# A change to a kernel

A Trainium2 kernel in Tile. Each change is traced through the code before it is run; then its result is given, and at the end why.

## The inputs

From the reference program:

~~~python
D_MODEL = 1024
BATCH = 1
SEQ = 256
DEPTH = 2
DEC_BATCH = 8
DEC_SEQ = 4
PAST_LEN = 2048
PAGE_SIZE = 128
CHUNK = 64
BR_W = D_MODEL // 2
N_BRANCH = 3
M_HEADS = 4
M_HD = BR_W // M_HEADS
M_W = M_HEADS * M_HD
G_HEADS = 4
G_DK = BR_W // (2 * G_HEADS)
G_DV = BR_W // G_HEADS
G_KW = G_HEADS * G_DK
G_VW = G_HEADS * G_DV
G_RANK = 16
G_TAU = 16.0
S_HD = 64
S_HEADS = BR_W // S_HD
S_W = S_HEADS * S_HD
S_GROUPS = 2
S_HG = S_HEADS // S_GROUPS
S_STATE = 64
S_CONV = 4
S_XBC = S_W + 2 * S_GROUPS * S_STATE
P_HEADS = 8
P_NKEYS = 128
P_EXPERTS = P_NKEYS * P_NKEYS
P_QDIM = 256
P_HALF = P_QDIM // 2
P_TOPK = 16
P_BLOCK = 128
DN_ALPHA = (2.0 * DEPTH) ** 0.25
DN_BETA = (8.0 * DEPTH) ** -0.25
EPS = 1e-5
IN_SIZES = (M_W, M_W, M_W, M_W, M_HEADS, M_HEADS,
            G_KW, G_KW, G_VW, G_VW, G_RANK,
            S_W, S_XBC, S_HEADS,
            N_BRANCH * D_MODEL)
IN_W = sum(IN_SIZES)
kernel_name = 'hybrid_mlstm_gla_ssd_peer_step'
~~~

The reference program's inputs, by name, type and shape:

~~~text
x_prompt: float32 [1, 256, 1024]
x_sample: float32 [8, 4, 1024]
state_mlstm_C: float32 [2, 8, 4, 128, 128]
state_mlstm_n: float32 [2, 8, 4, 128]
state_mlstm_m: float32 [2, 8, 4]
state_gla_S: float32 [2, 8, 4, 64, 128]
state_ssm_h: float32 [2, 8, 8, 64, 64]
state_conv: float32 [2, 8, 3, 768]
w_in: float32 [2, 1024, 7968]
m_i_bias: float32 [2, 4]
m_f_bias: float32 [2, 4]
m_norm: float32 [2, 512]
g_a_up: float32 [2, 16, 256]
g_a_bias: float32 [2, 256]
g_norm: float32 [2, 512]
s_conv_w: float32 [2, 4, 768]
s_conv_b: float32 [2, 768]
s_dt_bias: float32 [2, 8]
s_A_log: float32 [2, 8]
s_D: float32 [2, 8]
s_norm: float32 [2, 512]
w_branch: float32 [2, 3, 512, 1024]
w_out: float32 [2, 1024, 1024]
ln1_g: float32 [2, 1024]
ln1_b: float32 [2, 1024]
p_wq: float32 [2, 1024, 2048]
p_keys: float32 [2, 8, 2, 128, 128]
p_u: float32 [2, 16384, 1024]
p_v: float32 [2, 16384, 1024]
ln2_g: float32 [2, 1024]
ln2_b: float32 [2, 1024]
~~~

## The kernel

This version passes the check below. Parts that the changes do not touch are left out, as marked.

~~~python
import math
from contextlib import ExitStack
import concourse.bass as bass
import concourse.tile as tile
from concourse import mybir
F32 = mybir.dt.float32
F32R = mybir.dt.float32r
BF16 = mybir.dt.bfloat16
I32 = mybir.dt.int32
U8 = mybir.dt.uint8
U32 = mybir.dt.uint32
AF = mybir.ActivationFunctionType
OP = mybir.AluOpType
AX = mybir.AxisListType
PSUM = bass.MemoryType.PSUM
DEPTH = 2
T = 288
TP = 256
SEGS = ((0, 128), (128, 128), (256, 32))
NEG = -1.0e30
# ... lines 21 to 26 stand in the diff
                  ("l1g", 8), ("l1b", 8), ("l2g", 8), ("l2b", 8), ("alog", 1)):
    PC[_name] = _n
    _n += _w
NPC = _n
C_SMALL, C_XBC, C_MQ, C_MK, C_MV, C_GQK, C_GV, C_SZ, C_MO, C_GR, C_GATE = 0, 1, 7, 11, 15, 19, 23, 27, 31, 35, 39
NCT = 63
def bc(ap, shape):
    return ap.to_broadcast(shape)
class Kernel:
    def __init__(self, tc, I, O, stop=None, dbg=None):
        self.tc, self.nc, self.I, self.O, self.stop, self.dbg = tc, tc.nc, I, O, stop, dbg
        nc = self.nc
        self.pe, self.ve, self.ac, self.gp, self.sy = nc.tensor, nc.vector, nc.scalar, nc.gpsimd, nc.sync
    def dump(self, name, ap):
        if self.dbg is not None and name in self.dbg:
            self.sy.dma_start(self.dbg[name], ap)
    def ps_pj(self, name):
        return self.psum.tile([128, 512], F32, tag="pj", name=name, bufs=2)
    def ps_rc(self, name):
        return self.psum.tile([128, 512], F32, tag="rc", name=name, bufs=6)
    def build(self):
        tc = self.tc
        with ExitStack() as ctx:
            self.cpool = ctx.enter_context(tc.tile_pool(name="const", bufs=1))
            self.stream = ctx.enter_context(tc.tile_pool(name="stream", bufs=2))
            self.keep = ctx.enter_context(tc.tile_pool(name="keep", bufs=1))
            self.psum = ctx.enter_context(tc.tile_pool(name="psum", bufs=1, space=PSUM))
            with tc.tile_pool(name="ctmp", bufs=1) as self.ctmp:
                self.constants()
            self.xT = self.keep.tile([128, 8, T], F32, name="xT")
            for k in range(8):
                self.sy.dma_start(self.xT[:, k], self.I["x"][:, k])
# ... lines 59 to 63 left out
            for k in range(8):
                self.sy.dma_start(self.O["y"][:, k], self.xT[:, k])
    def constants(self):
        ve, gp = self.ve, self.gp
        def const(shape, dt, name):
            t = self.cpool.tile(shape, dt, name=name)
            setattr(self, name, t)
            return t
        def temp(shape, dt, name):
            return self.ctmp.tile(shape, dt, name=name)
        jp = temp([128, 128], I32, "jp")
        gp.iota(jp, pattern=[[1, 128]], base=0, channel_multiplier=-1)
        ident = const([128, 128], F32, "ident")
# ... lines 77 to 84 stand in the diff
        gp.iota(si, pattern=[[0, 1]], base=0, channel_multiplier=1)
        masks = const([128, 7, 128], U8, "masks")
# ... lines 87 to 90 left out
        for l in range(7):
# ... lines 92 to 94 left out
            ve.tensor_scalar(ta, ti, tf, 1.0, op0=OP.subtract, op1=OP.is_equal)
            ve.tensor_scalar(ti, ti, 1, None, op0=OP.bitwise_and)
            ve.tensor_tensor(masks[:, l], ta, ti, op=OP.mult)
        ve.tensor_scalar(ts, si, 2, None, op0=OP.logical_shift_right)
        ve.tensor_copy(tf, ts)
        bm8 = const([128, 8], F32, "bm8")
        ve.tensor_scalar(bm8, tj[:, :8], tf, None, op0=OP.is_equal)
        ve.tensor_scalar(ti, tj, 2, None, op0=OP.logical_shift_right)
        ve.tensor_scalar(ta, ti, tf, NEG, op0=OP.not_equal, op1=OP.mult)
        negs = const([32, 32], F32, "negs")
        ve.tensor_tensor(negs, ta[:32, :32], negm[:32, :32], op=OP.min)
        selg = const([8, 4, 128], F32, "selg")
# ... lines 107 to 109 left out
        iota = const([128, 128], F32, "iota")
        ve.tensor_copy(iota, tj)
        iota16 = const([128, 16], BF16, "iota16")
# ... lines 113 to 115 left out
        ve.tensor_scalar(aident, ident, ALPHA, None, op0=OP.mult)
        sel32 = const([128, 32], F32, "sel32")
        ve.tensor_copy(tf, si)
        ve.tensor_scalar(ta, tj, tf, None, op0=OP.subtract)
        ve.tensor_copy(ti, ta)
        ve.tensor_scalar(ti, ti, 31, None, op0=OP.bitwise_and)
# ... lines 122 to 126 left out
        for x, val in ((rm, 0.0), (rb, -3.0e38)):
# ... lines 128 to 131 left out
        self.ve.tensor_tensor(lo, r, hi.bitcast(F32), op=OP.subtract)
    def weights(self, src):
        r = self.stream.tile([128, 8, 128], F32, tag="raw", name="raw", bufs=3)
        self.sy.dma_start(r, src)
        hi = self.stream.tile([128, 8, 128], F32R, tag="hi", name="hi", bufs=2)
# ... lines 137 to 139 left out
    def mm3(self, ps, pairs):
        n = len(pairs)
        for k, (wh, wl, xh, xl) in enumerate(pairs):
            self.pe.matmul(ps, wh, xh, start=(k == 0), stop=False)
            self.pe.matmul(ps, wh, xl, start=False, stop=False)
            self.pe.matmul(ps, wl, xh, start=False, stop=(k == n - 1))
    def proj(self, src, name):
        hi, lo = self.weights(src)
        ps = self.ps_pj(name)[:, :T]
        self.mm3(ps, [(hi[:, k], lo[:, k], self.xh[:, k], self.xl[:, k]) for k in range(8)])
        return ps
    def win(self, j):
        return self.proj(self.I["win"][self.L, j], f"pz{j}")
    def pc(self, name, i=0, lo=0, hi=128):
        return self.par[lo:hi, PC[name] + i:PC[name] + i + 1]
    def layer(self):
        tc, L, I = self.tc, self.L, self.I
        self.par = self.keep.tile([128, NPC], F32, tag="par", name="par")
        self.sy.dma_start(self.par, I["par"][L])
        self.xh = self.keep.tile([128, 8, T], F32R, tag="xh", name="xh")
        self.xl = self.keep.tile([128, 8, T], F32R, tag="xl", name="xl")
        for k in range(8):
            self.split(self.xT[:, k], self.xh[:, k], self.xl[:, k])
        with tc.tile_pool(name="mix", bufs=1) as self.mx:
            self.mixers()
        if self.stop == ("mix", L):
# ... lines 166 to 176 stand in the diff
        ve, ac, sy, pe, L, I, O = self.ve, self.ac, self.sy, self.pe, self.L, self.I, self.O
        mx = self.mx
        ps = self.win(C_SMALL)
        z0 = self.row("z0", 128)
        ac.activation(z0, ps, AF.Identity, bias=self.pc("zb"))
        u0 = self.row("u0", 128)
        ac.activation(u0, z0, AF.Abs)
        ac.activation(u0, u0, AF.Exp, scale=-1.0)
        ac.activation(u0, u0, AF.Ln, bias=1.0)
        self.li = self.row("li", 4)
        ve.tensor_copy(self.li, z0[0:4])
        self.lf = self.row("lf", 4)
        ve.scalar_tensor_tensor(self.lf, z0[32:36], 0.0, u0[32:36], op0=OP.min, op1=OP.subtract)
        self.dt = self.row("dt", 8)
        ve.scalar_tensor_tensor(self.dt, z0[64:72], 0.0, u0[64:72], op0=OP.max, op1=OP.add)
        self.ga = self.row("ga", 16)
# ... lines 193 to 195 left out
        self.gla()
        self.merge()
# ... lines 198 to 219 stand in the diff
            ex = self.row("cvx", 128)
# ... lines 221 to 229 stand in the diff
        dt = self.dt
        acol = mx.tile([8, 1], F32, tag="acol", name="acol")
        ac.activation(acol, self.pc("alog", 0, 0, 8), AF.Exp)
        rs = mx.tile([128, T], F32, tag="rs", name="rs")
        ve.memset(rs, 0.0)
        ve.tensor_copy(rs[0:8], dt)
        da = self.row("da", 8)
        ve.tensor_scalar(da, dt, acol, -1.0, op0=OP.mult, op1=OP.mult)
        lam = self.row("lam", 8)
        ve.tensor_tensor_scan(lam, self.rm[:8], da, 0.0, op0=OP.mult, op1=OP.add)
        ve.tensor_scalar(rs[32:40], lam, -1.0, None, op0=OP.mult)
        dl = self.row("dl", 8)
        for c0, c in ((0, 128), (TP, 4)):
            c1 = TP if c0 == 0 else T
            v = lam[:, c0:c1].rearrange("p (n t) -> p n t", t=c)
            ve.tensor_tensor(dl[:, c0:c1].rearrange("p (n t) -> p n t", t=c),
                             bc(v[:, :, c - 1:c], [8, (c1 - c0) // c, c]), v, op=OP.subtract)
        ac.activation(rs[64:72], dl, AF.Exp)
        hS = [self.st4(f"hS{i}", [128, 4, 4, 64]) for i in range(2)]
# ... lines 249 to 251 left out
        ys = self.z4("ys")
        for sg, (c0, n) in enumerate(SEGS):
            cols = slice(c0, c0 + n)
            smp = sg == 2
            pt = self.ps_rc("pt")
            pe.transpose(pt[:n, :128], rs[:, cols], self.ident)
            col = mx.tile([128, 128], F32, tag="col", name="col", bufs=2)
            ve.tensor_copy(col[:n], pt[:n, :128])
# ... lines 260 to 262 left out
            xdt = self.w2("xdt")
            ve.tensor_tensor(xdt[:n].rearrange("p (h d) -> p h d", d=64),
                             px[:n].rearrange("p (h d) -> p h d", d=64),
                             bc(col[:n, 0:8].unsqueeze(2), [n, 8, 64]), op=OP.mult)
            xw = self.w2("xw")
            ve.tensor_tensor(xw[:n].rearrange("p (h d) -> p h d", d=64),
                             xdt[:n].rearrange("p (h d) -> p h d", d=64),
                             bc(col[:n, 64:72].unsqueeze(2), [n, 8, 64]), op=OP.mult)
            pb = self.ps_rc("pb")
            pe.transpose(pb[:n, :128], act2[:, 0, cols], self.ident)
            if smp:
                bt = mx.tile([32, 8, 128], F32, tag="vm", name="bt", bufs=2)
                ve.tensor_tensor(bt, bc(pb[:n, None, :128], [n, 8, 128]),
                                 bc(self.bm8[:n].unsqueeze(2), [n, 8, 128]), op=OP.mult)
            else:
                bt = mx.tile([128, 128], F32, tag="bt", name="bt", bufs=2)
                ac.activation(bt[:n], pb[:n, :128], AF.Copy)
            pcb = [self.ps_rc(f"pcb{g}")[:, :n] for g in range(2)]
# ... lines 281 to 287 stand in the diff
                    pe.matmul(pd[:n, h4], bc(self.ident[:8, g * 4 + h4:g * 4 + h4 + 1], [8, n]), lam[:, cols], start=True, stop=False)
# ... lines 289 to 296 stand in the diff
                    pe.matmul(pl[:, h4], self.selg[:, h4], lam[:, cols], start=True, stop=True)
                el = self.w2("el")[:, :4 * n].rearrange("p (h t) -> p h t", t=n)
                ac.activation(el, pl, AF.Exp)
                ch = self.w2("ch")[:, :4 * n].rearrange("p (h t) -> p h t", t=n)
                ve.tensor_tensor(ch, el, bc(act2[:, None, 1, cols], [128, 4, n]), op=OP.mult)
            py = [self.ps_rc(f"py{g}")[:, :2 * n].rearrange("p (i t) -> p i t", t=n) for g in range(2)]
            for i in range(4):
                g = i // 2
                for h2 in range(2):
# ... lines 306 to 312 stand in the diff
                                  start=False, stop=True, skip_group_check=True)
                    elif sg == 2:
                        for b in range(8):
                            pe.matmul(po[:, 4 * b:4 * b + 4], hS[b // 4][g * 64:(g + 1) * 64, b % 4, h4],
                                      ch[g * 64:(g + 1) * 64, h4, 4 * b:4 * b + 4],
                                      start=False, stop=True, skip_group_check=True)
            for i in range(4):
                ve.scalar_tensor_tensor(ys[:, i, cols], act4[:, i, cols], self.pc("sd", i), py[i // 2][:, i % 2],
                                        op0=OP.mult, op1=OP.add)
            if not smp:
# ... lines 323 to 326 left out
                if sg == 0:
                    ac.activation(hP, ph, AF.Copy)
                else:
                    ve.tensor_tensor(hP, hP, bc(el[:, :, n - 1:n], [128, 4, 64]), op=OP.mult)
                    ve.tensor_tensor(hP, hP, ph, op=OP.add)
# ... lines 332 to 348 left out
    def mlstm(self):
        ve, ac, sy, pe, L, I, O, mx = self.ve, self.ac, self.sy, self.pe, self.L, self.I, self.O, self.mx
# ... lines 351 to 361 left out
        ve.tensor_tensor(c, li, b, op=OP.subtract)
# ... lines 363 to 366 left out
        ve.tensor_tensor_scan(M, self.rb, c, 0.0, op0=OP.add, op1=OP.max)
# ... lines 368 to 376 left out
        ve.tensor_tensor(m, b, M, op=OP.add)
        nM = self.row("nM", 4)
        ve.tensor_scalar(nM, M, -1.0, None, op0=OP.mult)
        ex = mx.tile([4, 2 * T + 10], F32, tag="ex", name="ex")
# ... lines 381 to 400 left out
        for base, dst, scale in ((C_MQ, q, 128 ** -0.5), (C_MK, k, 1.0), (C_MV, v, 1.0)):
# ... lines 402 to 406 left out
        for sg, (c0, n) in enumerate(SEGS):
            cols = slice(c0, c0 + n)
            smp = sg == 2
            N4 = 4 * n
            r4 = lambda a: a[:, :N4].rearrange("p (h t) -> p h t", t=n)
            pt = self.ps_rc("pt")
            pe.transpose(pt[:n, :128], rs[:, cols], self.ident)
            col = mx.tile([128, 128], F32, tag="col", name="col", bufs=2)
# ... lines 415 to 424 left out
            pk = self.ps_rc("pk")
# ... lines 426 to 429 left out
            pd = r4(self.ps_rc("pd"))
# ... lines 431 to 446 left out
            if sg:
                pe_ = r4(self.ps_rc("pein"))
                for h in range(4):
                    pe.matmul(pe_[:, h], bc(self.ident[:4, h:h + 1], [4, 128]), ex[:, cols], start=True, stop=True)
                qe = r4(self.w2("qe"))
                ve.tensor_tensor(qe, q[:, :, cols], pe_, op=OP.mult)
                qn = r4(self.w2("qn"))
                if smp:
# ... lines 455 to 460 left out
            for h in range(4):
                pe.matmul(pn[:, h], vt[:n, h * 128:(h + 1) * 128], St[:n, h], start=True, stop=(sg == 0),
                          skip_group_check=True)
                if sg == 1:
                    pe.matmul(pn[:, h], CP[:, h], qe[:, h], start=False, stop=True, skip_group_check=True)
                elif sg == 2:
# ... lines 467 to 471 left out
            pe.matmul(pdn, self.ones[:n], Sf[:n], start=True, stop=(sg == 0))
            if sg:
                pe.matmul(pdn, self.ones, qn.rearrange("p h t -> p (h t)"), start=False, stop=True)
            denf = den.rearrange("p h t -> p (h t)")
            ac.activation(sqd := self.w2("dabs")[:, :N4], pdn, AF.Abs)
            ve.tensor_tensor(denf, sqd, denf, op=OP.max)
            hr = self.w2("hr")[:, :N4]
# ... lines 479 to 492 stand in the diff
                for h in range(4):
                    pe.matmul(pc_[:, h], kt[:n, h * 128:(h + 1) * 128], wv[:n, h * 128:(h + 1) * 128],
# ... lines 495 to 498 left out
                if sg == 0:
                    ac.activation(CP, pc_, AF.Copy)
                    ac.activation(nP, pn_, AF.Copy)
                else:
                    ve.tensor_tensor(CP, CP, bc(ec[:, :, 1:2], [128, 4, 128]), op=OP.mult)
                    ve.tensor_tensor(CP, CP, pc_, op=OP.add)
                    ve.tensor_tensor(nP, nP, ec[:, :, 1], op=OP.mult)
                    ve.tensor_tensor(nP, nP, pn_, op=OP.add)
                    sy.dma_start(O["pC"][L], CP)
                    sy.dma_start(O["pn"][L], nP)
            else:
# ... lines 510 to 512 left out
                for h in range(4):
                    vm = mx.tile([32, 8, 128], F32, tag="vm", name="vm", bufs=2)
# ... lines 515 to 517 left out
                    for bh in range(2):
                        pc_ = self.ps_rc("pc_").rearrange("p (b d) -> p b d", d=128)
                        pe.matmul(pc_, kt[:32, h * 128:(h + 1) * 128], vm[:, 4 * bh:4 * bh + 4], start=True, stop=True)
                        ve.tensor_tensor(CS[h][:, 4 * bh:4 * bh + 4], CS[h][:, 4 * bh:4 * bh + 4], pc_, op=OP.add)
# ... lines 522 to 529 left out
    def gla(self):
        ve, ac, sy, pe, L, I, O, mx = self.ve, self.ac, self.sy, self.pe, self.L, self.I, self.O, self.mx
# ... lines 532 to 538 left out
        for hp in range(2):
            ps = self.ps_rc("pla")[:, :T]
# ... lines 541 to 558 left out
        att.append(mx.tile([32, 4, 32], F32, tag="att2", name="att2"))
# ... lines 560 to 566 left out
        for sg, (c0, n) in enumerate(SEGS):
# ... lines 568 to 589 left out
        ac.activation(QE, lam, AF.Exp, scale=TAU)
# ... lines 591 to 594 left out
        ve.tensor_tensor(QE, QE, q, op=OP.mult)
# ... lines 596 to 598 left out
        ac.activation(KE, KE, AF.Exp, scale=TAU)
        ve.tensor_tensor(KE, KE, k, op=OP.mult)
        SP = mx.tile([128, 2, 128], F32, tag="SP", name="SP")
        hg = self.z4("hg")
        for sg, (c0, n) in enumerate(SEGS):
            cols = slice(c0, c0 + n)
            smp = sg == 2
# ... lines 606 to 609 left out
            vt = self.w2("vt")
            ac.activation(vt[:n], pv[:n], AF.Copy)
            pk = self.ps_rc("pk")
            for hp in range(2):
                pe.transpose(pk[:n, hp * 128:(hp + 1) * 128], KE[:, hp, cols], self.ident)
            kt = self.w2("kt")
            ac.activation(kt[:n, :256], pk[:n, :256], AF.Copy)
            po2 = [self.ps_rc(f"po{h2}")[:, :2 * n].rearrange("p (h t) -> p h t", t=n) for h2 in range(2)]
            for h in range(4):
                r, hp = slice(64 * (h % 2), 64 * (h % 2) + 64), h // 2
                po = po2[h % 2][:, hp]
                pe.matmul(po, vt[:n, h * 128:(h + 1) * 128], att[sg][:n, h], start=True, stop=(sg == 0),
                          skip_group_check=True)
                if sg == 1:
                    pe.matmul(po, SP[r, hp], QE[r, hp, cols], start=False, stop=True, skip_group_check=True)
                elif sg == 2:
                    for b in range(8):
                        pe.matmul(po[:, 4 * b:4 * b + 4], SS[hp][r, b], QE[r, hp, c0 + 4 * b:c0 + 4 * b + 4],
                                  start=False, stop=True, skip_group_check=True)
            sq = r4(self.w2("sq"))
# ... lines 630 to 638 stand in the diff
                pst = self.ps_rc("pst")[:, :256].rearrange("p (h d) -> p h d", d=128)
                for h in range(4):
                    pe.matmul(pst[64 * (h % 2):64 * (h % 2) + 64, h // 2], kt[:n, h * 64:(h + 1) * 64],
                              vt[:n, h * 128:(h + 1) * 128], start=True, stop=True)
                if sg == 0:
                    ac.activation(SP, pst, AF.Copy)
                else:
                    for hp in range(2):
                        ve.scalar_tensor_tensor(SP[:, hp], SP[:, hp], elc[:, hp:hp + 1], pst[:, hp],
                                                op0=OP.mult, op1=OP.add)
                    sy.dma_start(O["pS"][L], SP)
            else:
                for hp in range(2):
# ... lines 652 to 654 left out
                        vm = mx.tile([32, 8, 128], F32, tag="vm", name="vm", bufs=2)
# ... lines 656 to 659 left out
                    for bh in range(2):
# ... lines 661 to 665 left out
                        ve.tensor_tensor(SS[hp][:, 4 * bh:4 * bh + 4], SS[hp][:, 4 * bh:4 * bh + 4], pst, op=OP.add)
                for i in range(2):
                    sy.dma_start(O["sS"][L][:, i], SS[i])
        self.hg = hg
        self.dump(f"hg{L}", hg)
    def silu(self, ps, dst):
        ex = self.row("sx", 128)
        self.ac.activation(ex, ps, AF.Sigmoid)
# ... lines 674 to 701 stand in the diff
            self.dump(f"brg{L}_{i}", raw)
        bs = branch("bs")
        for g in range(2):
# ... lines 705 to 718 stand in the diff
                ve.scalar_tensor_tensor(raw, self.ys[:, i], self.pc("sn", i), rstd, op0=OP.mult, op1=OP.mult)
                self.split(raw, bs[0][:, i], bs[1][:, i])
                self.dump(f"brs{L}_{i}", raw)
        mixed = [self.z4("mixed0"), self.z4("mixed1")]
        wb = None
# ... lines 724 to 737 stand in the diff
                    ve.tensor_tensor(mo, ps, sg[0], op=OP.mult)
                else:
                    ve.tensor_tensor(sg[n], ps, sg[n], op=OP.mult)
                    ve.tensor_tensor(mo, mo, sg[n], op=OP.add)
        for i in range(2):
            self.dump(f"mixed{L}_{i}", mixed[i])
        mh = self.keep.tile([128, 8, T], F32R, tag="xh", name="mh")
        ml = self.keep.tile([128, 8, T], F32R, tag="xl", name="ml")
        for k in range(8):
            self.split(mixed[k // 4][:, k % 4], mh[:, k], ml[:, k])
        xT = self.xT
        self.xh, self.xl = mh, ml
        pmu = self.ps_rc("pmu")[:, :T]
# ... lines 751 to 765 stand in the diff
            ve.tensor_tensor(xT[:, o], xT[:, o], rstd, op=OP.mult)
            ve.tensor_scalar(xT[:, o], xT[:, o], self.pc("l1g", o), self.pc("l1b", o), op0=OP.mult, op1=OP.add)
            self.split(xT[:, o], self.xh[:, o], self.xl[:, o])
        self.dump(f"h1{L}", xT)
    def peer(self):
        tc = self.tc
        with tc.tile_pool(name="pk", bufs=1) as self.pk:
# ... lines 773 to 792 stand in the diff
    def alloc_picks(self):
        pk = self.pk
        self.pi = pk.tile([128, TP], F32, name="pi")
        self.pj = pk.tile([128, TP], F32, name="pj")
        self.pg = pk.tile([128, TP], F32, name="pg")
        self.se = pk.tile([128, 32], I32, name="se")
        self.sv = pk.tile([128, 32], I32, name="sv")
        self.sg = pk.tile([128, 32], F32, name="sg")
        self.sd = pk.tile([128, 32], F32, name="sd")
    def slot(self, j):
        return self.WA[:, j] if j < J1 else self.WB[:, j - J1]
    def routing(self):
        ve, ac, sy, pe, L, I, tk = self.ve, self.ac, self.sy, self.pe, self.L, self.I, self.tk
        val = [tk.tile([128, 8 if s < 2 else 2, 2, 16], F32, name=f"val{s}") for s in range(3)]
# ... lines 807 to 815 left out
        for grp in range(2):
            qT = tk.tile([128, 8, T], F32, tag="qT", name="qT")
            keys = self.stream.tile([128, 8, 128], F32, tag="raw", name="keys", bufs=3)
            sy.dma_start(keys, I["keys"][L, grp])
            for m in range(8):
                ac.activation(qT[:, m], self.proj(I["wq"][L, 8 * grp + m], "pq"), AF.Copy)
            banks = []
            for t in range(2):
                for half in range(2):
                    p = self.ps_rc("psc").rearrange("p (m k) -> p m k", k=128)
                    for m in range(4):
                        pe.matmul(p[:, m], qT[:, 4 * half + m, t * 128:(t + 1) * 128], keys[:, 4 * half + m],
                                  start=True, stop=True)
                    banks.append((t, half, p))
            for s2 in range(2):
                s = 2 * grp + s2
                for m in range(4):
                    pe.matmul(pss[32 * s:32 * s + 32, m], qT[:, 4 * s2 + m, TP:], keys[:, 4 * s2 + m],
                              start=True, stop=True)
            for t, half, p in banks:
# ... lines 836 to 845 stand in the diff
            cand = tk.tile([128, H, 80], F32, tag="cand", name="cand")
            s0, s1 = v[:, :, 0], v[:, :, 1]
            a0 = 0
            for g, (na, nbb) in enumerate(((1, 16), (1, 16), (2, 8), (4, 4), (8, 2))):
                ve.tensor_tensor(cand[:, :, 16 * g:16 * g + 16].rearrange("p h (a b) -> p h a b", b=nbb),
                                 bc(s0[:, :, a0:a0 + na].unsqueeze(3), [128, H, na, nbb]),
                                 bc(s1[:, :, None, 0:nbb], [128, H, na, nbb]), op=OP.add)
# ... lines 853 to 862 stand in the diff
            z = tk.tile([128, H], F32, tag="z", name="z")
            ve.tensor_reduce(z, top, axis=AX.X, op=OP.add)
            ve.reciprocal(z, z)
# ... lines 866 to 872 stand in the diff
            ve.tensor_scalar(gq, p32, 4, None, op0=OP.logical_shift_right)
            ve.tensor_scalar(r, p32, 15, None, op0=OP.bitwise_and)
            sh = it("sh")
            ve.tensor_scalar(sh, gq, -1.0, 5.0, op0=OP.mult, op1=OP.add)
# ... lines 877 to 881 left out
            ve.tensor_tensor(bq, r, t2, op=OP.subtract)
            ve.tensor_tensor(t2, bc(self.one_i[:, 0:1].unsqueeze(2), [128, H, 16]), gq, op=OP.logical_shift_left)
# ... lines 884 to 890 stand in the diff
                ve.tensor_copy(pf, place)
# ... lines 892 to 894 left out
                for h0 in range(0, H, 2):
                    eq = tk.tile([128, 2, 16, 16], BF16, tag="eq", name="eq", bufs=2)
                    ve.tensor_tensor(eq, bc(pf[:, h0:h0 + 2].unsqueeze(3), [128, 2, 16, 16]),
# ... lines 898 to 942 stand in the diff
        self.acc = acc
        work = self.sample_experts()
        for j in range(128):
            w = self.slot(j)
            wh = pk.tile([128, TP], F32R, tag="wh", name="wh", bufs=2)
            wl = pk.tile([128, TP], F32R, tag="wl", name="wl", bufs=2)
# ... lines 949 to 951 left out
            for t in range(2):
                tc_ = slice(t * 128, (t + 1) * 128)
                for lhs, rhs in ((wh, hf), (wh, lf), (wl, hf)):
# ... lines 955 to 961 stand in the diff
        ve, ac, sy, pe, gp, L, I, pk = self.ve, self.ac, self.sy, self.pe, self.gp, self.L, self.I, self.pk
# ... lines 963 to 965 left out
        ve.tensor_copy(hx, bc(self.xT[:, :, None, TP:], [128, 8, 4, 32]))
        hrep = rep[:, 0]
        for d in range(2):
            ps = self.ps_rc("phr")
            for k in range(4):
                pe.matmul(ps[:, k * 128:(k + 1) * 128], hx[:, 4 * d + k].rearrange("p s t -> p (s t)"), self.ident,
                          start=True, stop=True)
            ac.activation(hrep[:, d * 512:(d + 1) * 512], ps, AF.Copy)
        yield
# ... lines 975 to 979 left out
        for r in range(32):
            g = gather(I["u"].rearrange("l e d -> (l e) d"), self.se, r)
            ve.scalar_tensor_tensor(g, g, 1.0, hrep, op0=OP.mult, op1=OP.mult, accum_out=self.sd[:, r:r + 1])
            yield
        ac.activation(self.sd, self.sd, AF.Gelu)
        ve.tensor_tensor(self.sd, self.sd, self.sg, op=OP.mult)
        vf = I["v"].rearrange("l j i d -> (l j i) d")
        sacc = rep[:, 0]
        for r in range(32):
# ... lines 989 to 991 left out
            else:
                ve.scalar_tensor_tensor(sacc, g, self.sd[:, r:r + 1], sacc, op0=OP.mult, op1=OP.add)
            yield
        self.sacc = sacc
    def finish(self):
        ve, ac, sy, pe, L, I, n2, xT = self.ve, self.ac, self.sy, self.pe, self.L, self.I, self.n2, self.xT
        for g in range(3):
# ... lines 999 to 1007 left out
            for k in range(8):
                pe.matmul(acc[k // 4][:n, (k % 4) * 128:(k % 4) * 128 + 128], xT[:, k, c0:c0 + n], self.aident,
                          start=False, stop=True, skip_group_check=True)
            st = n2.tile([128, 2, 6], F32, tag="st", name="st", bufs=2)
            for d in range(2):
# ... lines 1013 to 1019 stand in the diff
                                 op0=OP.subtract, op1=OP.mult)
            for d in range(2):
                p = self.ps_pj("pty")
# ... lines 1023 to 1025 left out
                for k in range(4):
                    kk = 4 * d + k
                    ac.activation(xT[:, kk, c0:c0 + n], p[:, k * n:(k + 1) * n], AF.Identity,
                                  bias=self.pc("l2b", kk), scale=self.pc("l2g", kk))
        self.dump(f"x{L}", xT)
def _layout(a):
# ... lines 1032 to 1035 left out
    xa = np.concatenate([a["x_prompt"].reshape(TP, 1024), a["x_sample"].reshape(32, 1024)], 0)
    out["x"] = c(xa.T.reshape(8, 128, T).transpose(1, 0, 2))
    w = a["w_in"]
    names = ("mq", "mk", "mv", "mo", "mi", "mf", "gq", "gk", "gv", "gr", "ga", "sz", "sxbc", "sdt", "gate")
    sizes = (512, 512, 512, 512, 4, 4, 256, 256, 512, 512, 16, 512, 768, 8, 3072)
    col, o = {}, 0
    for nm, s in zip(names, sizes):
        col[nm] = w[:, :, o:o + s]
        o += s
    small = np.zeros((DEPTH, 1024, 128), w.dtype)
    small[:, :, 0:4] = col["mi"]
    small[:, :, 32:36] = col["mf"]
    small[:, :, 64:72] = col["sdt"]
    small[:, :, 96:112] = col["ga"]
    gate = col["gate"].reshape(DEPTH, 1024, 3, 8, 128).transpose(0, 1, 3, 2, 4).reshape(DEPTH, 1024, 3072)
# ... lines 1051 to 1055 left out
    out["win"] = tiles(big)
# ... lines 1057 to 1065 left out
    par = np.zeros((DEPTH, 128, NPC), w.dtype)
# ... lines 1067 to 1089 left out
_OUTS = {
    "y": (128, 8, T),
# ... lines 1092 to 1096 left out
def _unlayout(o):
    import numpy as np
    c = np.ascontiguousarray
    y = o["y"].transpose(1, 0, 2).reshape(1024, T).T
    gS = lambda s, b: s.reshape(DEPTH, 2, 64, 2, b, 128).transpose(0, 4, 3, 1, 2, 5).reshape(DEPTH, b, 4, 64, 128)
    gh = lambda s, b: s.reshape(DEPTH, 2, 64, b, 4, 64).transpose(0, 3, 1, 4, 5, 2).reshape(DEPTH, b, 8, 64, 64)
    return tuple(c(t) for t in (
        y[:TP].reshape(1, TP, 1024), y[TP:].reshape(8, 4, 1024),
# ... lines 1105 to 1108 left out
def kernel(**inputs):
# ... lines 1110 to 1114 left out
    feed, I, O = {}, {}, {}
    for name, a in arrays.items():
        feed["in_" + name] = a
        I[name] = nc.dram_tensor("in_" + name, a.shape, mybir.dt.from_np(a.dtype), kind="ExternalInput").ap()
    for name, shape in _OUTS.items():
        O[name] = nc.dram_tensor("out_" + name, shape, F32, kind="ExternalOutput").ap()
    with tile.TileContext(nc) as tc:
        Kernel(tc, I, O).build()
    r = run_bass_kernel_spmd(nc, [feed], core_ids=[0])
    return _unlayout({name: r.results[0]["out_" + name] for name in _OUTS})
~~~

## The check

Each version is built for the chip and then run in the instruction-level simulator with its race detector on. The run must end, and the outputs must be finite and agree with the reference within bounds. A version can fail by a data race, a semaphore race, a deadlock, NaN or inf, wrong values, a read of memory that it has not written, or a refusal by the build. The simulator fills memory that was never written with NaN and refuses most reads of bytes that still belong to an earlier tile. Tile gives a tile its slot at its first write; tiles of one tag take their slots in the order in which the code first writes them, while other ready work may be reordered; a deadlock over slots is found when the kernel is built.

## Change 1, to the kernel above

~~~diff
--- before.py
+++ after.py
@@ -21,6 +21,8 @@
 ALPHA = (2.0 * DEPTH) ** 0.25
 EPS = 1e-5
 J1 = 108
+NZ4 = 12
+NGATE = 14
 PC = {}
 _n = 0
 for _name, _w in (("zb", 1), ("mn", 4), ("gn", 4), ("sn", 4), ("sd", 4), ("gab", 2), ("cw", 24), ("cb", 6),
@@ -77,8 +79,8 @@
         ve.tensor_scalar(ident, jp, 0.0, None, op0=OP.is_equal)
         negm = const([128, 128], F32, "negm")
         ve.tensor_scalar(negm, jp, 0.0, NEG, op0=OP.is_lt, op1=OP.mult)
-        for name, val in (("ones", 1.0), ("om128", 1.0 / 128), ("om256", 1.0 / 256), ("om1024", 1.0 / 1024), ("epsc", EPS)):
-            ve.memset(const([128, 128 if name != "epsc" else 1], F32, name), val)
+        ve.memset(const([128, 128], F32, "ones"), 1.0)
+        ve.memset(const([128, 1], F32, "epsc"), EPS)
         tj = temp([128, 128], I32, "tj")
         gp.iota(tj, pattern=[[1, 128]], base=0, channel_multiplier=0)
         si = temp([128, 1], I32, "si")
@@ -166,11 +168,11 @@
             return
         self.peer()
     def z4(self, name):
-        return self.mx.tile([128, 4, T], F32, tag="z4", name=name, bufs=9)
+        return self.mx.tile([128, 4, T], F32, tag="z4", name=name, bufs=NZ4)
     def w2(self, name, n=512):
         return self.mx.tile([128, n], F32, tag="w2", name=name, bufs=8)
     def st4(self, name, shape):
-        return self.mx.tile(shape, F32, tag="st4", name=name, bufs=5)
+        return self.mx.tile(shape, F32, tag="st4", name=name, bufs=3)
     def row(self, name, p):
         return self.mx.tile([p, T], F32, tag="row", name=name, bufs=9)
     def mixers(self):
@@ -198,22 +200,25 @@
     def ssd(self):
         ve, ac, sy, pe, L, I, O, mx = self.ve, self.ac, self.sy, self.pe, self.L, self.I, self.O, self.mx
         NXP = 3 + TP + 56
-        xp = mx.tile([128, 6, NXP], F32, tag="xp", name="xp")
-        ve.memset(xp[:, :, 0:3], 0.0)
-        xps = xp[:, :, 259:].rearrange("p c (b r) -> p c b r", r=7)
+        xp = []
+        for half in range(2):
+            t = mx.tile([128, 3, NXP], F32, tag="z4", name=f"xp{half}", bufs=NZ4)
+            ve.memset(t[:, :, 0:3], 0.0)
+            xp += [t[:, i] for i in range(3)]
+        xps = [a[:, 259:].rearrange("p (b r) -> p b r", r=7) for a in xp]
         cst = mx.tile([128, 6, 8, 3], F32, tag="cst", name="cst")
         sy.dma_start(cst, I["conv"][L])
         for c in range(6):
-            ve.tensor_copy(xps[:, c, :, 0:3], cst[:, c])
+            ve.tensor_copy(xps[c][:, :, 0:3], cst[:, c])
         act4 = self.z4("xs")
         act2 = mx.tile([128, 2, T], F32, tag="bc", name="bcs")
         for c in range(6):
             ps = self.win(C_XBC + c)
-            ac.activation(xp[:, c, 3:3 + TP], ps[:, :TP], AF.Copy)
-            ac.activation(xps[:, c, :, 3:7], ps[:, TP:].rearrange("p (b r) -> p b r", r=4), AF.Copy)
+            ac.activation(xp[c][:, 3:3 + TP], ps[:, :TP], AF.Copy)
+            ac.activation(xps[c][:, :, 3:7], ps[:, TP:].rearrange("p (b r) -> p b r", r=4), AF.Copy)
             cv = self.row("cv", 128)
-            for o_, view in ((cv[:, :TP], lambda j: xp[:, c, j:j + TP]),
-                             (cv[:, TP:].rearrange("p (b r) -> p b r", r=4), lambda j: xps[:, c, :, j:j + 4])):
+            for o_, view in ((cv[:, :TP], lambda j: xp[c][:, j:j + TP]),
+                             (cv[:, TP:].rearrange("p (b r) -> p b r", r=4), lambda j: xps[c][:, :, j:j + 4])):
                 ac.activation(o_, view(0), AF.Identity, bias=self.pc("cb", c), scale=self.pc("cw", c * 4))
                 for j in range(1, 4):
                     ve.scalar_tensor_tensor(o_, view(j), self.pc("cw", c * 4 + j), o_, op0=OP.mult, op1=OP.add)
@@ -221,9 +226,9 @@
             ac.activation(ex, cv, AF.Sigmoid)
             ve.tensor_tensor(act4[:, c] if c < 4 else act2[:, c - 4], cv, ex, op=OP.mult)
         cso = mx.tile([128, 6, 9, 3], F32, tag="cso", name="cso")
-        ve.tensor_copy(cso[:, :, 8], xp[:, :, TP:TP + 3])
         for c in range(6):
-            ve.tensor_copy(cso[:, c, 0:8], xps[:, c, :, 4:7])
+            ve.tensor_copy(cso[:, c, 8], xp[c][:, TP:TP + 3])
+            ve.tensor_copy(cso[:, c, 0:8], xps[c][:, :, 4:7])
         sy.dma_start(O["pconv"][L], cso[:, :, 8])
         sy.dma_start(O["sconv"][L], cso[:, :, 0:8])
         self.dump(f"act{L}", act4)
@@ -281,7 +286,7 @@
             for g in range(2):
                 pe.matmul(pcb[g][:n], act2[g * 64:(g + 1) * 64, 0, cols],
                           act2[g * 64:(g + 1) * 64, 1, cols], start=True, stop=True)
-            w = mx.tile([128, 2, 4, n], F32, tag="wdec" if not smp else "wdecs", name="w")
+            w = [self.w2(f"w{g}")[:, :4 * n].rearrange("p (h t) -> p h t", t=n) for g in range(2)]
             for g in range(2):
                 pd = self.ps_rc("pd")[:, :4 * n].rearrange("p (h t) -> p h t", t=n)
                 for h4 in range(4):
@@ -289,8 +294,8 @@
                     pe.matmul(pd[:n, h4], self.ident[:n, :n], (self.negs if smp else self.negm)[:n, :n],
                               start=False, stop=True)
                 for h4 in range(4):
-                    ac.activation(w[:n, g, h4], pd[:n, h4], AF.Exp, bias=col[:n, 32 + g * 4 + h4:33 + g * 4 + h4])
-                ve.tensor_tensor(w[:n, g], w[:n, g], bc(pcb[g][:n, None, :], [n, 4, n]), op=OP.mult)
+                    ac.activation(w[g][:n, h4], pd[:n, h4], AF.Exp, bias=col[:n, 32 + g * 4 + h4:33 + g * 4 + h4])
+                ve.tensor_tensor(w[g][:n], w[g][:n], bc(pcb[g][:n, None, :], [n, 4, n]), op=OP.mult)
             if sg:
                 pl = self.ps_rc("pl")[:, :4 * n].rearrange("p (h t) -> p h t", t=n)
                 for h4 in range(4):
@@ -306,7 +311,7 @@
                     h = 2 * i + h2
                     h4 = h - 4 * g
                     po = py[g][64 * h2:64 * h2 + 64, i % 2]
-                    pe.matmul(po, xdt[:n, h * 64:(h + 1) * 64], w[:n, g, h4], start=True, stop=(sg == 0),
+                    pe.matmul(po, xdt[:n, h * 64:(h + 1) * 64], w[g][:n, h4], start=True, stop=(sg == 0),
                               skip_group_check=True)
                     if sg == 1:
                         pe.matmul(po, hP[g * 64:(g + 1) * 64, h4], ch[g * 64:(g + 1) * 64, h4],
@@ -479,14 +484,14 @@
             ve.reciprocal(denf, denf)
             ve.tensor_tensor(hr, pn.rearrange("p h t -> p (h t)"), denf, op=OP.mult)
             pmu = self.ps_rc("pmu")[:, :N4]
-            pe.matmul(pmu, self.om128, hr, start=True, stop=True)
-            ve.tensor_tensor(hr, hr, pmu, op=OP.subtract)
+            pe.matmul(pmu, self.ones, hr, start=True, stop=True)
+            ve.scalar_tensor_tensor(hr, pmu, -1.0 / 128, hr, op0=OP.mult, op1=OP.add)
             sq = self.w2("sq")[:, :N4]
             ac.activation(sq, hr, AF.Square)
             pvar = self.ps_rc("pvar")[:, :N4]
-            pe.matmul(pvar, self.om128, sq, start=True, stop=True)
+            pe.matmul(pvar, self.ones, sq, start=True, stop=True)
             rstd = self.w2("rstd")[:, :N4]
-            self.rsqrt(rstd, pvar)
+            self.rsqrt(rstd, pvar, 128)
             ve.tensor_tensor(hm[:, :, cols], r4(hr), r4(rstd), op=OP.mult)
             if not smp:
                 pc_ = self.ps_rc("pc_").rearrange("p (h d) -> p h d", d=128)
@@ -630,9 +635,9 @@
             for h2 in range(2):
                 ac.activation(sq[:, h2::2], po2[h2], AF.Square)
             pr = self.ps_rc("pr")[:, :4 * n]
-            pe.matmul(pr, self.om128, sq.rearrange("p h t -> p (h t)"), start=True, stop=True)
+            pe.matmul(pr, self.ones, sq.rearrange("p h t -> p (h t)"), start=True, stop=True)
             rstd = self.w2("rstd")[:, :4 * n]
-            self.rsqrt(rstd, pr)
+            self.rsqrt(rstd, pr, 128)
             for h2 in range(2):
                 ve.tensor_tensor(hg[:, h2::2, cols], po2[h2], r4(rstd)[:, h2::2], op=OP.mult)
             if not smp:
@@ -674,28 +679,33 @@
         self.ve.tensor_tensor(dst, ps, ex, op=OP.mult)
     def sigmoid(self, ps, dst):
         self.ac.activation(dst, ps, AF.Sigmoid)
-    def rsqrt(self, dst, x, n=128):
-        self.ac.activation(dst, x, AF.Ln, bias=self.epsc[:n, 0:1])
+    def rsqrt(self, dst, x, count, n=128):
+        self.ac.activation(dst, x, AF.Ln, bias=self.epsc[:n, 0:1], scale=1.0 / count)
         self.ac.activation(dst, dst, AF.Exp, scale=-0.5)
     def merge(self):
         ve, ac, sy, pe, L, I, O, mx = self.ve, self.ac, self.sy, self.pe, self.L, self.I, self.O, self.mx
         br = []
         def branch(name):
-            t = [mx.tile([128, 4, T], F32R, tag="z4", name=name + s, bufs=9) for s in "hl"]
+            t = [mx.tile([128, 4, T], F32R, tag="z4", name=name + s, bufs=NZ4) for s in "hl"]
             br.append(t)
             return t
+        so, sr, ss = self.z4("so"), self.z4("sr"), self.z4("ss")
+        for i in range(4):
+            self.sigmoid(self.win(C_MO + i), so[:, i])
+        for i in range(4):
+            self.silu(self.win(C_GR + i), sr[:, i])
+        for i in range(4):
+            self.silu(self.win(C_SZ + i), ss[:, i])
         bm = branch("bm")
         for i in range(4):
-            sz = self.row("sgm", 128)
-            self.sigmoid(self.win(C_MO + i), sz)
+            sz = so[:, i]
             raw = self.row("raw", 128)
             ve.scalar_tensor_tensor(raw, self.hm[:, i], self.pc("mn", i), sz, op0=OP.mult, op1=OP.mult)
             self.split(raw, bm[0][:, i], bm[1][:, i])
             self.dump(f"brm{L}_{i}", raw)
         bg = branch("bg")
         for i in range(4):
-            sz = self.row("sgg", 128)
-            self.silu(self.win(C_GR + i), sz)
+            sz = sr[:, i]
             raw = self.row("raw", 128)
             ve.scalar_tensor_tensor(raw, self.hg[:, i], self.pc("gn", i), sz, op0=OP.mult, op1=OP.mult)
             self.split(raw, bg[0][:, i], bg[1][:, i])
@@ -705,14 +715,13 @@
             pr = self.ps_rc("prs")[:, :T]
             for j in range(2):
                 i = 2 * g + j
-                sz = self.row("sgs", 128)
-                self.silu(self.win(C_SZ + i), sz)
+                sz = ss[:, i]
                 ve.tensor_tensor(self.ys[:, i], self.ys[:, i], sz, op=OP.mult)
                 sq = self.row("sqs", 128)
                 ac.activation(sq, self.ys[:, i], AF.Square)
-                pe.matmul(pr, self.om256, sq, start=(j == 0), stop=(j == 1))
+                pe.matmul(pr, self.ones, sq, start=(j == 0), stop=(j == 1))
             rstd = self.row("rss", 128)
-            self.rsqrt(rstd, pr)
+            self.rsqrt(rstd, pr, 256)
             for j in range(2):
                 i = 2 * g + j
                 raw = self.row("raw", 128)
@@ -724,14 +733,14 @@
         for o in range(8):
             sg = []
             for n in range(3):
-                g = mx.tile([128, T], F32, tag="gate", name="gate", bufs=6)
+                g = mx.tile([128, T], F32, tag="gate", name="gate", bufs=NGATE)
                 self.sigmoid(self.win(C_GATE + 3 * o + n), g)
                 sg.append(g)
             for n in range(3):
                 if (3 * o + n) % 2 == 0:
                     wb = self.weights(I["wbr"][L, (3 * o + n) // 2])
                 off = 4 * ((3 * o + n) % 2)
-                ps = self.ps_pj("pbr")[:, :T]
+                ps = self.ps_rc("pbr")[:, :T]
                 self.mm3(ps, [(wb[0][:, off + k], wb[1][:, off + k], br[n][0][:, k], br[n][1][:, k]) for k in range(4)])
                 mo = mixed[o // 4][:, o % 4]
                 if n == 0:
@@ -751,15 +760,15 @@
         for o in range(8):
             ps = self.proj(I["wout"][L, o], "pout")
             ve.scalar_tensor_tensor(xT[:, o], xT[:, o], ALPHA, ps, op0=OP.mult, op1=OP.add)
-            pe.matmul(pmu, self.om1024, xT[:, o], start=(o == 0), stop=(o == 7))
+            pe.matmul(pmu, self.ones, xT[:, o], start=(o == 0), stop=(o == 7))
         pvar = self.ps_rc("pvar")[:, :T]
         for o in range(8):
-            ve.tensor_tensor(xT[:, o], xT[:, o], pmu, op=OP.subtract)
+            ve.scalar_tensor_tensor(xT[:, o], pmu, -1.0 / 1024, xT[:, o], op0=OP.mult, op1=OP.add)
             sq = self.row("sqn", 128)
             ac.activation(sq, xT[:, o], AF.Square)
-            pe.matmul(pvar, self.om1024, sq, start=(o == 0), stop=(o == 7))
+            pe.matmul(pvar, self.ones, sq, start=(o == 0), stop=(o == 7))
         rstd = self.row("rsn", 128)
-        self.rsqrt(rstd, pvar)
+        self.rsqrt(rstd, pvar, 1024)
         self.xh = self.keep.tile([128, 8, T], F32R, tag="xh", name="hh")
         self.xl = self.keep.tile([128, 8, T], F32R, tag="xl", name="hl")
         for o in range(8):
@@ -773,20 +782,19 @@
             with tc.tile_pool(name="wa", bufs=1) as wa:
                 self.WA = wa.tile([128, J1, TP], F32, name="WA")
                 self.alloc_picks()
+                self.jdone = self.tdone = 0
                 with tc.tile_pool(name="tk", bufs=1) as self.tk:
-                    work = self.routing()
-                    for j in range(J1):
-                        self.u_tile(j)
-                        for _ in range(2):
-                            next(work, None)
-                    for _ in work:
-                        pass
+                    for _ in self.routing():
+                        if _ and self.jdone < J1:
+                            self.u_tile()
                 with tc.tile_pool(name="wb", bufs=1) as wb:
                     self.WB = wb.tile([128, 128 - J1, TP], F32, name="WB")
-                    for t in range(0, TP, 4):
-                        self.gates4(t)
-                    for j in range(J1, 128):
-                        self.u_tile(j)
+                    j0 = self.jdone
+                    while self.tdone < TP or self.jdone < 128:
+                        if self.tdone < TP:
+                            self.gates4()
+                        if (self.jdone - j0) * TP < (128 - j0) * self.tdone:
+                            self.u_tile()
                     self.experts()
             with tc.tile_pool(name="n2", bufs=1) as self.n2:
                 self.finish()
@@ -836,10 +844,10 @@
                 for m in range(4):
                     h, j = divmod(8 * grp + 4 * half + m, 2)
                     top16(p[:, m], 128, val[t][:, h, j], idx[t][:, h, j], 128)
-                    yield
+                    yield 1
         for m in range(4):
             top16(pss[:, m], 128, val[2][:, m // 2, m % 2], idx[2][:, m // 2, m % 2], 128)
-            yield
+            yield 1
         for s in range(3):
             H = 8 if s < 2 else 2
             v, ix = val[s], idx[s]
@@ -853,10 +861,10 @@
                 a0 += na
             top = tk.tile([128, H, 16], F32, tag="top", name="top")
             pos = tk.tile([128, H, 16], U32, tag="pos", name="pos")
-            yield
+            yield 1
             for h in range(H):
                 top16(cand[:, h], 128, top[:, h], pos[:, h], 80)
-                yield
+                yield 1
             tops, top = top, tk.tile([128, H, 16], F32, tag="tope", name="tope")
             ve.tensor_tensor(top, tops, bc(tops[:, :, 0:1], [128, H, 16]), op=OP.subtract)
             ac.activation(top, top, AF.Exp)
@@ -866,7 +874,7 @@
             gd = self.sg if s == 2 else top
             ve.tensor_tensor(gd.rearrange("p (h r) -> p h r", r=16) if s == 2 else gd, top,
                              bc(z.unsqueeze(2), [128, H, 16]), op=OP.mult)
-            yield
+            yield 1
             it = lambda n: tk.tile([128, H, 16], I32, tag="it", name=n, bufs=5)
             p32 = pos.bitcast(I32)
             gq, r = it("gq"), it("r")
@@ -884,7 +892,7 @@
             ve.tensor_scalar(t2, t2, 1, None, op0=OP.logical_shift_right)
             aq = t1
             ve.tensor_tensor(aq, t1, t2, op=OP.add)
-            yield
+            yield 1
             out = []
             for w_, place in ((0, aq), (1, bq)):
                 pf = tk.tile([128, H, 16], BF16, tag="pf", name="pf")
@@ -898,45 +906,54 @@
                                      bc(self.iota16[:, None, None, :], [128, 2, 16, 16]), op=OP.is_equal)
                     ve.tensor_tensor(eq, eq, bc(kf[:, h0:h0 + 2].unsqueeze(2), [128, 2, 16, 16]), op=OP.mult)
                     ve.tensor_reduce(res[:, h0:h0 + 2], eq, axis=AX.X, op=OP.add)
-                    yield
+                    yield 1
                 out.append(res)
             if s < 2:
                 for src, dst in ((out[0], self.pi), (out[1], self.pj), (top, self.pg)):
                     pt = self.ps_rc("ptk")
                     pe.transpose(pt[:, :128], src.rearrange("p h r -> p (h r)"), self.ident)
                     ac.activation(dst[:, s * 128:(s + 1) * 128], pt[:, :128], AF.Copy)
-                yield
+                yield 1
             else:
                 f = lambda x: x.rearrange("p h r -> p (h r)")
                 for dst, hi, lo in ((self.se, out[0], out[1]), (self.sv, out[1], out[0])):
                     ve.scalar_tensor_tensor(dst, f(hi), 128.0, f(lo), op0=OP.mult, op1=OP.add)
                     if L:
                         ve.tensor_scalar(dst, dst, float(L * 16384), None, op0=OP.add)
-                yield
-    def u_tile(self, j):
+                yield 1
+    def u_tile(self):
+        ac, j, t = self.ac, self.jdone, self.tdone
+        self.jdone += 1
         hi, lo = self.weights(self.I["ut"][self.L, j])
         ps = self.ps_pj("pu")[:, :TP]
         self.mm3(ps, [(hi[:, k], lo[:, k], self.xh[:, k, :TP], self.xl[:, k, :TP]) for k in range(8)])
-        if j < J1:
-            self.ac.activation(self.slot(j), ps, AF.Gelu)
-        else:
+        w = self.slot(j)
+        if t < TP:
+            ac.activation(w[:, t:], ps[:, t:], AF.Gelu)
+        if t:
             ge = self.pk.tile([128, TP], F32, tag="wl", name="ge", bufs=2)
-            self.ac.activation(ge, ps, AF.Gelu)
-            self.ve.tensor_tensor(self.slot(j), self.slot(j), ge, op=OP.mult)
-    def gates4(self, t0):
+            ac.activation(ge[:, :t], ps[:, :t], AF.Gelu)
+            self.ve.tensor_tensor(w[:, :t], w[:, :t], ge[:, :t], op=OP.mult)
+    def gates4(self):
         ve, ac, pe, gp, pk = self.ve, self.ac, self.pe, self.gp, self.pk
+        t0, jd = self.tdone, self.jdone
+        self.tdone += 4
         ps = self.ps_rc("pg").rearrange("p (t j) -> p t j", j=128)
         for t in range(4):
             c = slice(t0 + t, t0 + t + 1)
-            oi = pk.tile([128, 128], F32, tag="oi", name="oi", bufs=2)
+            oi = pk.tile([128, 128], F32, tag="oi", name="oi", bufs=4)
             gp.tensor_scalar(oi, self.iota, self.pi[:, c], None, op0=OP.is_equal)
-            oj = pk.tile([128, 128], F32, tag="oj", name="oj", bufs=2)
+            oj = pk.tile([128, 128], F32, tag="oj", name="oj", bufs=4)
             ve.tensor_scalar(oj, self.iota, self.pj[:, c], self.pg[:, c], op0=OP.is_equal, op1=OP.mult)
             pe.matmul(ps[:, t], oi, oj, start=True, stop=True)
         pt = ps.rearrange("p t j -> p j t")
-        w = self.WA[:, :, t0:t0 + 4]
-        ve.tensor_tensor(w, w, pt[:, :J1], op=OP.mult)
-        ac.activation(self.WB[:, :, t0:t0 + 4], pt[:, J1:], AF.Copy)
+        tt = slice(t0, t0 + 4)
+        for W, a, b in ((self.WA, 0, J1), (self.WB, J1, 128)):
+            m = min(max(jd, a), b)
+            if m > a:
+                ve.tensor_tensor(W[:, :m - a, tt], W[:, :m - a, tt], pt[:, a:m], op=OP.mult)
+            if m < b:
+                ac.activation(W[:, m - a:, tt], pt[:, m:b], AF.Copy)
     def experts(self):
         ve, ac, sy, pe, gp, L, I, pk = self.ve, self.ac, self.sy, self.pe, self.gp, self.L, self.I, self.pk
         acc = [[self.ps_rc(f"acc{t}{d}") for d in range(2)] for t in range(2)]
@@ -955,7 +972,8 @@
                     for d in range(2):
                         pe.matmul(acc[t][d], lhs[:, tc_], rhs[:, d * 512:(d + 1) * 512],
                                   start=(j == 0 and lhs is wh and rhs is hf), stop=False, skip_group_check=True)
-            next(work, None)
+            if j % 2:
+                next(work, None)
         for _ in work:
             pass
     def sample_experts(self):
@@ -1013,7 +1031,7 @@
                 ve.bn_stats(st[:n, d], acc[d][:n])
             mv = n2.tile([128, 2], F32, tag="mv", name="mv", bufs=2)
             ve.bn_aggr(mv[:n], st[:n])
-            self.rsqrt(mv[:n, 1:2], mv[:n, 1:2], n)
+            self.rsqrt(mv[:n, 1:2], mv[:n, 1:2], 1, n)
             y = n2.tile([128, 1024], F32, tag="y", name="y", bufs=2)
             for d in range(2):
                 ve.tensor_scalar(y[:n, d * 512:(d + 1) * 512], acc[d][:n], mv[:n, 0:1], mv[:n, 1:2],
~~~

### Trace

1. Hunks in order.
- Constants: `NZ4 = 12`, `NGATE = 14`; `om128`, `om256`, `om1024` are removed, `ones` and `epsc` stay.
- Pools: tag `z4` 9 to 12 slots, tag `st4` 5 to 3.
- `ssd`: `xp` becomes two [128, 3, 315] tiles on tag `z4`; the views change; `w` moves to two `w2` tiles.
- `mlstm`, `gla`: the means use `ones` with the scale applied later; `rsqrt` gains `count`.
- `merge`: three `z4` tiles `so`, `sr`, `ss` are filled early; `gate` 6 to 14 slots; `pbr` moves from `pj` to `rc`; norms are rescaled.
- `peer`, `routing`, `u_tile`, `gates4`: counters `jdone`, `tdone`; `yield 1`; `oi`, `oj` 2 to 4 slots.
- `experts`: the generator advances on odd `j`. `finish`: `rsqrt(..., 1, n)`.

2. Constants. Do the rescaled sums give the same means? `pmu` now holds a sum, and `scalar_tensor_tensor(hr, pmu, -1.0 / 128, hr, op0=mult, op1=add)` gives hr - sum/128. `pvar` is a sum of squares, and Ln takes `scale=1.0 / count` with `epsc` as bias, so it is ln(mean + eps). The counts are 128 in `mlstm` and `gla`, 256 in `ssd`'s norm (two tiles of 128), 1024 in `merge`, and 1 in `finish`, where `bn_aggr` already gives a variance. One PSUM tensor input per VectorE instruction keeps the PSUM rule of the Trainium skill ("PSUM — Partial Sum Buffer"). No printed line still names `om*`; left-out lines cannot be checked for it.

3. Convolution buffers. A half is 3*315*4 = 3780 bytes per partition, inside the `z4` slot of 4*288*4 = 4608. Channel c=0 is `xp[0]`, c=2 is the last of half 0, c=5 the last of half 1. The sample view starts at 259 and holds 56 = 8*7. Who writes columns 0:3? The `memset` of each half. Columns 3:259 come from the first ACT copy, sample columns 0:3 from `cst`, 3:7 from the second copy. Tap j=3 reads up to column 258, and sample tap 3 reads 3:7. `cso` reads 256:259 and 4:7, all written.

4. `w` in `w2`. Per segment the printed `w2` tiles are `xdt`, `xw`, `w0`, `w1`, and for sg>0 `el`, `ch`: six of eight. A next segment's `xdt` waits only for tiles of earlier work whose readers come earlier in code. `w[g][:n, h4]` at n=128 is 128 columns of 4*128 = 512, and at n=32 it is 4*32. This closes on the count.

5. `st4` 5 to 3. Which tiles use it? Printed: `hS = [self.st4(f"hS{i}", [128, 4, 4, 64]) for i in range(2)]`, 4096 bytes each. The mLSTM sample states `CS[h]` for h in 0..3 are indexed `CS[h][:, 4 * bh:4 * bh + 4]` against a [128, 4, 128] PSUM view with bh up to 1, so each is [128, 8, 128], also 4096 bytes. `SS[hp]` has the same form. The allocation of `CS` is in left-out lines; its size and the old count of five (four plus one) fit `st4`, but no printed line proves it.

6. Suppose `CS` is on `st4`; can three slots serve four tiles? CS0, CS1, CS2 take the slots by their loads. CS3's load waits for CS0's last access. CS0's last accesses are the update `ve.tensor_tensor(CS[h][:, 4*bh...], CS[h]..., pc_, op=OP.add)` in the sample segment and its store. That update needs a `pc_` tile of tag `rc`.

7. When may that `pc_` be first written? Tag `rc` is written in code order. In segment 2 the order is `pn`, `pdn`, then `pmu`, then `pvar`, and only then the `pc_` of the CS loop. `pmu` is the matmul over `hr`, and `hr` is `ve.tensor_tensor(hr, pn.rearrange(...), denf)`, which reads all four heads of `pn`. The `sg == 2` branch of the `pn` loop, whose inside is left out, is where the old state is applied with the query, by analogy with `SS[hp][r, b]` in `gla`; head 3 therefore needs CS3.

8. The chain: CS3 load → release of CS0 → its `pc_` update → `pc_` after `pmu` in tag `rc` → `hr` → `pn[:, 3]` → CS3. Does reordering of ready work open it? The CS0 update's own inputs `kt` and `vm` do not need CS3, yet the tag order holds `pc_` behind `pmu`. Six `rc` slots do not help, since it is order and not number that binds. With five slots all four states were live together and the chain did not exist. Under the supposition of step 6 it is a cycle on every schedule, found at build.

9. The other `st4` users: two `hS` and two `SS` live in different mixers. `hS` is at most two at a time and fits three slots, and `SS` likewise waits only for earlier mixers' stores.

10. `merge` slots. Live: `hm`, `hg`, `ys`, `so`, `sr`, `ss` = 6, then `bm` 8, `bg` 10, `bs` 12. `mixed0` and `mixed1` need two more; `hm` and `so` are last read in the `bm` loop, so two slots free with no need of `mixed`. `rc` takes `pbr` one at a time, each read by one or two VectorE instructions, and `pmu` comes later. The gate ring holds 14 against 3 live.

11. Space. Growth is 3*4608 + 8*1152 = 23040. Savings are xp 7560, wdec 4096 + wdecs 1024, st4 8192, om 1536 = 22408. Net is +632 bytes before padding; the total cannot be formed from what is printed.

12. `peer`. Printed yields in `routing`: 32 + 4 + 20 + 20 + 8 = 84, so `jdone` is 84 if the left-out lines add none. First `gates4`: t0=0, jd=84; WA rows 0..83 are multiplied, rows 84..107 copied; WB has m=108=a, so all 20 rows are copied. Then 0 < 44*4, so `u_tile` j=84, t=4: Gelu into `w[:, 4:]`, and `w[:, :4]`, written by the copy, is multiplied. Next gates have jd=85 and multiply row 84. At tdone=252, 43*256 = 11008 < 11088 brings jdone to 128. The last gates multiply all rows of both, and the loop ends at 256 and 128. Every element is written once and multiplied once.

13. `experts`: odd j gives 64 advances, and `for _ in work` drains the rest before `sacc` is used. `oi`, `oj` only gain slots; GpSimd's operands `iota` and `pi` are SBUF.

14. Weighing. The arithmetic, views and counters hold. The one heavy suspicion is `bufs=3` on `st4` against four mLSTM states that must coexist through `pn` before `pmu`. It rests on an unseen allocation that size and the old count make likely. A deadlock over slots at build is forecast; the residual space question ranks behind it.

Verdict before the run: it deadlocks (chance of passing: 27 in 100).

### Result

The version deadlocked.

~~~text
DeadlockException: Deadlock detected!
Tile par_14518 (needed by I-14519, InstDMACopy from kernel.py::160) is waiting for a slot of tag 'par' (without tag= or offset=, a tile's tag is its name) of pool 'keep' (bufs=1); all of that tag's slots are held by par_174.
Tile CS3_893 (needed by I-897, InstDMACopy from kernel.py::358) is waiting for a slot of tag 'st4' of pool 'mix' (bufs=3); all of that tag's slots are held by CS0_890, CS1_891, CS2_892.
Tile vm_1656 (needed by I-1657, InstTensorTensor from kernel.py::520) is waiting for a slot of tag 'vm' (without tag= or offset=, a tile's tag is its name) of pool 'mix' (bufs=2); all of that tag's slots are held by vm_1636, vm_1646.
Tile pz33_2428 (needed by I-2429, InstMatmult from kernel.py::145) is waiting for a slot of tag 'pj' of pool 'psum' (bufs=2); all of that tag's slots are held by pz31_2364, pz32_2396.
Tile hi_2488 (needed by I-2490, InstActivation from kernel.py::133) is waiting for a slot of tag 'hi' (without tag= or offset=, a tile's tag is its name) of pool 'stream' (bufs=2); all of that tag's slots are held by hi_2424, hi_2456.
Tile raw_2588 (needed by I-2589, InstDMACopy from kernel.py::137) is waiting for a slot of tag 'raw' (without tag= or offset=, a tile's tag is its name) of pool 'stream' (bufs=3); all of that tag's slots are held by raw_2486, raw_2520, raw_2554.
If the tiles on a line above must be live at the same time, raise bufs= for their tag or give some of them another tag.
  line 1139, in kernel: with tile.TileContext(nc) as tc:
~~~

## Trying a fix

Steps 5 to 8 found it: CS3_893 waits for a slot of tag 'st4' (bufs=3), all held by CS0_890, CS1_891, CS2_892. The repair tried here supplies a fourth slot. Step 11's tight space makes a smaller gate ring the place to pay for it.

~~~diff
--- before.py
+++ after.py
@@ -23,5 +23,5 @@
 J1 = 108
 NZ4 = 12
-NGATE = 14
+NGATE = 9
 PC = {}
 _n = 0
@@ -173,5 +173,5 @@
         return self.mx.tile([128, n], F32, tag="w2", name=name, bufs=8)
     def st4(self, name, shape):
-        return self.mx.tile(shape, F32, tag="st4", name=name, bufs=3)
+        return self.mx.tile(shape, F32, tag="st4", name=name, bufs=4)
     def row(self, name, p):
         return self.mx.tile([p, T], F32, tag="row", name=name, bufs=9)
~~~

Four slots hold all four CS states through pn, so the cycle is gone; hS and SS need two each and wait only for earlier mixers. The slot adds 4096 bytes and five fewer gate slots save 5760, so step 11's net of +632 becomes -1032. Nine gate slots exceed the three live. The remaining risks are the unseen lines, a second hidden deadlock in the z4 ring, and the peer pools, where oi and oj grow. Chance of passing: 83 in 100.

The patched version passed the check.

The pass confirms that a fourth `st4` slot removes the deadlock. It cures the fault and adds no order to the states. `NGATE = 9` gives up part of the deeper gate ring, and no run tested whether that hunk was needed. "Step 11's tight space" is not what step 11 says: it gives a net and says that "the total cannot be formed". The patched version was not run on a chip.

## Why change 1 failed

The rule that decides the case: a ring needs as many slots as it has tiles that must all be written before any of them can be released; Tile first writes tiles of one tag in code order, and reordering cannot pass that. It comes from the slot order stated with the check. Before the change, `bufs=5` in `st4` protected the four sample states of `mlstm`.

The trace in hindsight. The cause was reached, and steps 5 to 8 decided it. One detail of step 10 is false: each `pbr` is read by a single VectorE instruction, not by one or two. Step 11 counts only the mixer phase and the constants; it leaves out the 4*512 = 2048 bytes that `oi` and `oj` add in the `pk` pool. Nothing in the verdict turned on either.

Steps 5 and 6 supposed that `CS` carries tag `st4`, which the message confirms. Step 7 guessed the left-out `sg == 2` branch by analogy with `gla`. The message names neither `pc_` nor `pmu`, so that link stays likely, though the run with a fourth slot agrees with it.

The failing run did not settle values, since it stopped at the build. The patched version passed with the hunks of steps 2, 3 and 12 unchanged, which bears out their values in the simulator. It fits in memory, but with 9 gate slots and four of `st4`, so whether 14 gate slots would fit beside the fourth state slot remains open.

To carry over. When a change lowers `bufs` of a shared tag, count the tiles of each user that must be live before the first can be released, and follow the release through the first-write order of the other tags it needs, here `rc` behind `pmu`.
